# A change to a kernel

A Trainium2 kernel in Tile. Each change is traced through the code before it is run; then its result is given, and at the end why.

## The inputs

From the reference program:

~~~python
D_MODEL = 1024
BATCH = 1
SEQ = 256
DEPTH = 2
D_FF = 2816
NORM_EPS = 1e-5
CONV_W = 3
HEAD_SIZE = 64
N_HEADS = D_MODEL // HEAD_SIZE
D_DECAY_LORA = 64
D_AAA_LORA = 64
D_MV_LORA = 32
D_GATE_LORA = 160
GN_EPS = 64e-5
N_MIX = 6
N_CONV = (DEPTH + 1) // 2
N_RWKV = DEPTH // 2
N_VRES = max(N_RWKV - 1, 0)
kernel_name = "hybrid_shortconv_rwkv7_macaron"
_drawn_inputs = setup_inputs
def setup_inputs(seed: int = 0) -> dict:
    key = jax.random.key(seed)
    ks = iter(jax.random.split(key, 40))
    nrm = lambda shape, scale: jax.random.normal(next(ks), shape, jnp.float32) * scale
    uni = lambda shape, lo, hi: jax.random.uniform(next(ks), shape, jnp.float32, lo, hi)
    D, F, H, N = D_MODEL, D_FF, N_HEADS, HEAD_SIZE
    R = N_RWKV
    return {
        "x": nrm((BATCH, SEQ, D), 1.0),
        "norm_g": 1.0 + nrm((DEPTH, 3, D), 0.02),
        "final_g": 1.0 + nrm((D,), 0.02),
        "ffn_w_gu": nrm((DEPTH, 2, D, 2 * F), D ** -0.5),
        "ffn_w_d": nrm((DEPTH, 2, F, D), F ** -0.5),
        "conv_w_in": nrm((N_CONV, D, 3 * D), D ** -0.5),
        "conv_w": nrm((N_CONV, CONV_W, D), CONV_W ** -0.5),
        "conv_w_out": nrm((N_CONV, D, D), D ** -0.5),
        "rwkv_mu": uni((R, N_MIX, D), 0.0, 1.0),
        "rwkv_w_rkv": nrm((R, 3, D, D), D ** -0.5),
        "rwkv_w0": uni((R, D), -5.0, 1.0),
        "rwkv_w1": nrm((R, D, D_DECAY_LORA), D ** -0.5),
        "rwkv_w2": nrm((R, D_DECAY_LORA, D), 0.1 * D_DECAY_LORA ** -0.5),
        "rwkv_a0": nrm((R, D), 0.1),
        "rwkv_a1": nrm((R, D, D_AAA_LORA), D ** -0.5),
        "rwkv_a2": nrm((R, D_AAA_LORA, D), 0.1 * D_AAA_LORA ** -0.5),
        "rwkv_g1": nrm((R, D, D_GATE_LORA), D ** -0.5),
        "rwkv_g2": nrm((R, D_GATE_LORA, D), D_GATE_LORA ** -0.5),
        "rwkv_k_k": 0.85 + nrm((R, D), 0.02),
        "rwkv_k_a": 1.0 + nrm((R, D), 0.02),
        "rwkv_r_k": nrm((R, H, N), 0.1),
        "rwkv_ln_w": 1.0 + nrm((R, D), 0.02),
        "rwkv_ln_b": nrm((R, D), 0.02),
        "rwkv_w_o": nrm((R, D, D), D ** -0.5),
        "rwkv_v0": 1.0 + nrm((N_VRES, D), 0.1),
        "rwkv_v1": nrm((N_VRES, D, D_MV_LORA), D ** -0.5),
        "rwkv_v2": nrm((N_VRES, D_MV_LORA, D), 0.1 * D_MV_LORA ** -0.5),
    }
def setup_inputs(seed=0):
    import zlib
    import numpy as np
    out = dict(_drawn_inputs(seed))
    spreads = {}
    factors = {'final_g': 21.532,
     'rwkv_w1': 8.0,
     'rwkv_w2': 8.0,
     'rwkv_a0': 2.925,
     'rwkv_a1': 4.096,
     'rwkv_a2': 3.281,
     'rwkv_k_k': 200.0,
     'rwkv_k_a': 6.442,
     'rwkv_ln_w': 58.918,
     'rwkv_ln_b': 61.254}
    for name, (base, spread) in spreads.items():
        noise = np.random.default_rng([zlib.crc32(name.encode()), seed]).standard_normal(out[name].shape)
        drawn = base * np.exp(spread * noise) if base else spread * noise
        out[name] = __import__('jax').numpy.asarray(drawn.astype(out[name].dtype))
    for name, factor in factors.items():
        out[name] = (out[name] * factor).astype(out[name].dtype)
    return out
~~~

## The kernel

This version passes the check below. Parts that the changes do not touch are left out, as marked.

~~~python
from contextlib import ExitStack, contextmanager
import concourse.bass as bass
import concourse.tile as tile
from concourse import mybir
from concourse._compat import with_exitstack
from concourse.masks import make_identity
F32 = mybir.dt.float32
F32R = mybir.dt.float32r
AF = mybir.ActivationFunctionType
ALU = mybir.AluOpType
AX = mybir.AxisListType
T = 256
D = 1024
F = 2816
H = 16
KT = D // 128
FT = F // 128
KAPPA = 0.6065306597126334
class Trunk:
    def __init__(self, ctx, tc, bufs):
        self.tc, self.nc = tc, tc.nc
        nc = tc.nc
        self.const = ctx.enter_context(tc.tile_pool(name="const", bufs=1))
        self.rwp = ctx.enter_context(tc.tile_pool(name="rwp", bufs=1))
        self.front = ctx.enter_context(tc.tile_pool(name="front", bufs=1))
        self.trp = ctx.enter_context(tc.tile_pool(name="trp", bufs=2, space=bass.MemoryType.PSUM))
        self.raw_bufs, self.hi_bufs, self.lo_bufs = bufs
        self.fixed = self.const.tile([128, 812], F32, name="fixed")
        self.fixed_used = 0
        self.ident = self.fixed_cols(128)
        make_identity(nc, self.ident)
        self.x = self.const.tile([128, 2, D], F32, name="x")
        self.nhalf = self.fixed_cols(8)
        nc.gpsimd.memset(self.nhalf, -0.5)
    def load(self, dst, src):
        return self.tc.keep_in_program_order(self.nc.sync.dma_start(dst, src))
    def fixed_cols(self, n):
        c0 = self.fixed_used
        self.fixed_used += n
        return self.fixed[:, c0:c0 + n]
    @contextmanager
    def wide_weights(self):
        with self.tc.tile_pool(name="wp", bufs=1, reuse_waits="tile") as self.wp:
            yield
    @contextmanager
    def banks(self, **bufs):
        with self.tc.tile_pool(name="ps", bufs=1, space=bass.MemoryType.PSUM, reuse_waits="tile") as ps:
            self.ps, self.bank_bufs = ps, bufs
            yield
    def bank(self, tag, name=None):
        return self.ps.tile([128, 512], F32, tag=tag, name=name or tag, bufs=self.bank_bufs[tag])
    def mm_bank(self, name):
        return self.bank("mm", name)
    def tr_bank(self, name):
        return self.trp.tile([128, 512], F32, tag="tr", name=name, bufs=2)
    def weights(self, src, shape, name):
        nc = self.nc
        raw = self.wp.tile(shape, F32, tag="raw", name="raw_" + name, bufs=self.raw_bufs)
        if isinstance(src, tuple):
            self.load(raw[:, :, 0], src[0])
            self.load(raw[:, :, 1], src[1])
        else:
            self.load(raw, src)
        hi = self.wp.tile(shape, F32R, tag="whi", name="hi_" + name, bufs=self.hi_bufs)
        lo = self.wp.tile(shape, F32R, tag="wlo", name="lo_" + name, bufs=self.lo_bufs)
        nc.scalar.copy(hi, raw)
        nc.vector.tensor_tensor(lo, raw, hi.bitcast(F32), ALU.subtract)
        return hi, lo
    def product(self, out, xh, xl, wh, wl, start, stop):
        mm = self.nc.tensor.matmul
        mm(out, xh, wh, start=start, stop=False)
        mm(out, xh, wl, start=False, stop=False)
        mm(out, xl, wh, start=False, stop=stop)
    def split(self, hi, lo, src):
        self.nc.scalar.copy(hi, src)
        self.nc.vector.tensor_tensor(lo, src, hi.bitcast(F32), ALU.subtract)
    def wide(self, shape, name, tag="xg", bufs=3):
        return self.front.tile(shape, F32, name=name, tag=tag, bufs=bufs)
    def bcast_row(self, row, name):
# ... lines 80 to 115 stand in the diff
        for n in groups:
            ws = [self.weights(w[(k0 + kc * i) * 128:(k0 + kc * i + kc) * 128, :].rearrange("(k p) n -> p k n", p=128),
                               [128, kc, D], "o") for i in range(n)]
            for t in range(2):
                for h in range(2):
                    for i in range(n):
                        wh, wl = ws[i]
                        for j in range(kc):
                            k = k0 + kc * i + j
# ... lines 125 to 140 stand in the diff
            for c in range(FT // 2):
                ps = [self.mm_bank(f"gu{t}") for t in range(2)]
                for kh in range(2):
                    wh, wl = self.weights(tuple(wv[:, 4 * kh:4 * kh + 4, u * F + c * 256:u * F + c * 256 + 256] for u in range(2)),
                                          [128, 4, 2, 256], "gu")
                    for t in range(2):
                        ts = slice(t * 128, t * 128 + 128)
                        for j in range(4):
                            k = 4 * kh + j
                            self.product(ps[t], xh[:, k, ts], xl[:, k, ts],
                                         wh[:, j].rearrange("p u f -> p (u f)"), wl[:, j].rearrange("p u f -> p (u f)"),
                                         k == 0, k == KT - 1)
                pt = self.tr_bank("aT").rearrange("p (j t) -> p j t", j=2)
                for t in range(2):
                    s = pool.tile([128, 256], F32, name="s", tag="s", bufs=2)
                    nc.scalar.activation(s, ps[t][:, 0:256], AF.Silu, scale=rstd[t])
                    a = pool.tile([128, 256], F32, name="a", tag="a", bufs=2)
                    nc.vector.scalar_tensor_tensor(a, ps[t][:, 256:512], rstd[t], s, ALU.mult, ALU.mult)
                    for j in range(2):
# ... lines 160 to 179 stand in the diff
            wv = w_in.rearrange("(k p) f -> p k f", p=128)
            def project(cols, shape):
                ps = [self.mm_bank(f"ci{t}") for t in range(2)]
                for kh in range(2):
                    ks = slice(4 * kh, 4 * kh + 4)
                    src = [wv[:, ks, c0:c0 + n] for c0, n in cols]
                    wh, wl = self.weights(tuple(src) if len(src) > 1 else src[0], shape, "ci")
                    if len(src) > 1:
                        wh = wh.rearrange("p k u f -> p k (u f)")
                        wl = wl.rearrange("p k u f -> p k (u f)")
                    for t in range(2):
                        ts = slice(t * 128, t * 128 + 128)
                        for j in range(4):
                            k = 4 * kh + j
                            self.product(ps[t], xh[:, k, ts], xl[:, k, ts], wh[:, j], wl[:, j], k == 0, k == KT - 1)
                return ps
            for c in range(4):
                ps = project([(D + c * 256, 256), (2 * D + c * 256, 256)], [128, 4, 2, 256])
                pt = self.tr_bank("zT").rearrange("p (j t) -> p j t", j=2)
                for t in range(2):
                    s = pool.tile([128, 256], F32, name="s", tag="s", bufs=2)
                    nc.scalar.activation(s, ps[t][:, 0:256], AF.Copy, scale=rstd[t])
                    z = pool.tile([128, 256], F32, name="z", tag="z", bufs=2)
                    nc.vector.scalar_tensor_tensor(z, ps[t][:, 256:512], rstd[t], s, ALU.mult, ALU.mult)
                    for j in range(2):
                        nc.tensor.transpose(out=pt[:, j, t * 128:t * 128 + 128], in_=z[:, j * 128:(j + 1) * 128],
                                            identity=self.ident)
                for j in range(2):
                    k = 2 * c + j
                    nc.vector.tensor_scalar(cT[:, k], pt[:, j], cw[:, 2, k:k + 1], None, op0=ALU.mult)
                    nc.vector.scalar_tensor_tensor(cT[:, k, 1:], pt[:, j, :T - 1], cw[:, 1, k:k + 1], cT[:, k, 1:],
                                                   ALU.mult, ALU.add)
                    nc.vector.scalar_tensor_tensor(cT[:, k, 2:], pt[:, j, :T - 2], cw[:, 0, k:k + 1], cT[:, k, 2:],
                                                   ALU.mult, ALU.add)
            for c in range(2):
                ps = project([(c * 512, 512)], [128, 4, 512])
                b = pool.tile([128, 2, 512], F32, name="b", tag="b", bufs=2)
                for t in range(2):
                    nc.scalar.activation(b[:, t], ps[t], AF.Copy, scale=rstd[t])
                for i in range(2):
                    pt = self.tr_bank("bT").rearrange("p (j t) -> p j t", j=2)
                    for t in range(2):
                        for j in range(2):
                            jj = 2 * i + j
                            nc.tensor.transpose(out=pt[:, j, t * 128:t * 128 + 128],
                                                in_=b[:, t, jj * 128:jj * 128 + 128], identity=self.ident)
                    ks = slice(4 * c + 2 * i, 4 * c + 2 * i + 2)
# ... lines 227 to 233 stand in the diff
        r0 = 0
        for src in src_list:
            s = src.rearrange("m (k p) -> (m k) p", p=128)
            self.load(v[r0:r0 + s.shape[0]], s)
            r0 += s.shape[0]
        pt = self.tr_bank("cvT")
        nc.tensor.transpose(out=pt[:, :rows], in_=v, identity=self.ident[:rows, :rows])
        vT = self.fixed_cols(rows)
        nc.vector.tensor_copy(vT, pt[:, :rows])
        return vT
    def wkv_constants(self):
        nc = self.nc
        sel = nc.gpsimd.affine_select
        def tri(op):
            m = self.fixed_cols(64)
            nc.gpsimd.memset(m, 1.0)
            for e in range(2):
                r = slice(64 * e, 64 * e + 64)
                sel(out=m[r], in_=m[r], pattern=[[1, 64]], base=0, channel_multiplier=-1, compare_op=op, fill=0.0)
            return m
        self.strict = tri(ALU.is_gt)
        self.incl = tri(ALU.is_ge)
        self.lev = {}
        for l in (1, 2, 4, 8, 16):
            self.lev[l] = m = self.fixed_cols(64)
            nc.gpsimd.memset(m, 0.0)
            for e in range(2):
                r = slice(64 * e, 64 * e + 64)
                v = m[r].rearrange("p (b h r) -> p b h r", h=2, r=l)[:, :, 0]
                nc.gpsimd.memset(v, 1.0)
                nb = 32 // l
                sel(out=v, in_=v, pattern=[[-2 * l, nb], [0, l]], base=-l, channel_multiplier=1,
                    compare_op=ALU.is_ge, fill=0.0)
                sel(out=v, in_=v, pattern=[[2 * l, nb], [0, l]], base=2 * l - 1, channel_multiplier=-1,
                    compare_op=ALU.is_ge, fill=0.0)
                sel(out=m[r], in_=m[r], pattern=[[-1, 64]], base=0, channel_multiplier=1,
                    compare_op=ALU.not_equal, fill=1.0)
        self.cum = self.fixed_cols(128)
        nc.gpsimd.memset(self.cum, 0.0)
        self.ind = self.fixed_cols(2)
        nc.gpsimd.memset(self.ind, 0.0)
        for e in range(2):
            r = slice(64 * e, 64 * e + 64)
            nc.gpsimd.tensor_copy(self.cum[r, r], self.incl[r])
            nc.gpsimd.memset(self.ind[r, e:e + 1], 1.0)
# ... lines 279 to 302 left out
    def wkv_prepare(self, pool, u, par, at, bt, kt, rt):
# ... lines 304 to 306 left out
        for i, pair in enumerate(((at, rt), (bt, kt))):
            pt = self.tr_bank("wT").rearrange("p (i q t) -> p i q t", i=2, q=2)
# ... lines 309 to 338 left out
        src = xr
        for l in (1, 2, 4, 8, 16, 32):
# ... lines 341 to 353 left out
            src = self.bank(f"xr{par}").rearrange("p (q i m) -> p q i m", q=4, i=2)
# ... lines 355 to 360 left out
    def wkv_chunk(self, pool, u, c, first, nxt, pc, y):
# ... lines 362 to 366 left out
        r1 = self.bank("r1").rearrange("p (q m) -> p q m", q=8)
        hy = self.bank("hy").rearrange("p (e q m) -> p e q m", e=2, q=4)
        both = [(p, e, slice(64 * e, 64 * e + 64)) for p in range(2) for e in range(2)]
# ... lines 370 to 372 left out
        nc.scalar.copy(rc, r1[:, 0:2])
        for p, e, re in both:
            nc.tensor.matmul(r1[re, 4 + p], tt[re, c, p], rc[re, p], start=True, stop=True)
        if not first:
            for i, (p, e, re) in enumerate(both):
                nc.tensor.matmul(hy[:, e, p], ar[:, c, p, e, e:e + 2], hvu[:, p, e], start=i == 0, stop=False)
        for e in range(2):
            re = slice(64 * e, 64 * e + 64)
            nc.vector.tensor_copy(hvu[re, :, e], r1[re, 4:6])
        for i, (p, e, re) in enumerate(both):
            nc.tensor.matmul(hy[:, e, p], s3[:, c, p, e], hvu[:, p, e], start=first and i == 0, stop=i == 3)
        for e in range(2):
            re, ro = slice(64 * e, 64 * e + 64), slice(64 - 64 * e, 128 - 64 * e)
            if nxt is not None:
                nc.vector.tensor_tensor(nxt[re, :, e], hy[re, e, 0:2], pc[re].unsqueeze(2).broadcast_to([64, 2, 64]),
                                        ALU.mult)
            nc.scalar.copy(self.tokens(y, c, e), hy[ro, e, 0:2])
    def narrow(self, src, shape, name, i):
        nc = self.nc
        raw = self.rwp.tile(shape, F32, tag="raw", name="raw_" + name, bufs=2)
        self.load(raw, src)
        lo = self.rwp.tile(shape, F32R, tag="wlo", name="lo_" + name, bufs=2)
        hi = self.rwp.tile(shape, F32R, tag="whi", name="hi_" + name, bufs=3)
# ... lines 396 to 405 stand in the diff
            gT = cp.tile([128, 2, T], F32, name="gT")
            lora = []
            for n in "wa":
                lT = cp.tile([65, T], F32, name=n + "T")
                nc.vector.memset(lT[64:65], 1.0)
                o = cp.tile([65, D], F32, name=n + "2")
                lora.append((lT, o))
            krv = {}
            def project(q, n, bank):
                wv = prm["w_rkv"]["rkv".index(n)].rearrange("(k p) f -> p k f", p=128)
                ps = self.bank(bank).rearrange("p (t n) -> p t n", t=2)
                xh, xl = xs[n]
                for k0 in (0, 4):
                    wh, wl = self.narrow(wv[:, k0:k0 + 4, q * 256:q * 256 + 256], [128, 4, 256], n, k0 // 4)
                    for t in range(2):
                        ts = slice(t * 128, t * 128 + 128)
                        for k in range(k0, k0 + 4):
                            self.product(ps[:, t], xh[:, k, ts], xl[:, k, ts], wh[:, k - k0], wl[:, k - k0],
                                         k == 0 and t == 0, k == KT - 1 and t == 1)
# ... lines 425 to 451 stand in the diff
            ts = slice(t * 128, t * 128 + 128)
            nc.vector.tensor_tensor(xx[:, :, ts], hT[:, :, ts], h0[:, :, ts], ALU.subtract)
        def mix(i, k0, n):
            m = pool.tile([128, n, T], F32, name="xs", bufs=3)
            for k in range(k0, k0 + n):
                nc.vector.scalar_tensor_tensor(m[:, k - k0], xx[:, k], mu[:, i, k:k + 1], h0[:, k],
                                               ALU.mult, ALU.add)
            return m
        def mix_split(i, n):
# ... lines 461 to 467 stand in the diff
            ps = [self.mm_bank("l") for _ in outs]
            for k0 in range(0, KT, 2):
                m = mix(i, k0, 2)
                for j in range(2):
                    c0 = 0
                    for z, o in zip(ps, outs):
                        wd = o.shape[0]
                        nc.tensor.matmul(z[:wd, 0:T], ws[:, k0 + j, c0:c0 + wd], m[:, j], start=k0 + j == 0,
# ... lines 476 to 494 stand in the diff
        self.load(g2[0], prm["g2"][0:128])
        self.load(g2[1][0:32], prm["g2"][128:160])
        hd = lambda z: z.rearrange("p (h j) -> p h j", j=64)
        bc = lambda z: z.unsqueeze(2).broadcast_to([128, 4, 64])
        T2 = lambda name, b=1: pool.tile([128, 256], F32, name=name, bufs=b)
        s4 = lambda name, b=2: pool.tile([128, 4], F32, name=name, bufs=b)
        rows, us, o = {}, [], {}
        def row_tile(q, names):
            tl = self.wide([128, len(names), 256], "rows")
            for i, n in enumerate(names):
                self.load(tl[:, i], prm[n][q * 256:q * 256 + 256].partition_broadcast(128))
                rows[q, n] = tl[:, i]
        def start(n):
            q, t = divmod(n, 2)
            ts, cs = slice(t * 128, t * 128 + 128), slice(q * 256, q * 256 + 256)
            if t == 0:
                row_tile(q, ("k_k", "k_a", "r_k"))
                row_tile(q, ("ln_w", "ln_b"))
            u = dict(ar=self.ar[n % 3], bon=s4("bon", 4), hvu=[])
            us.append(u)
            u["s3"] = pool.tile([128, 2, 2, 2, 2, 64], F32, name="s3", bufs=3)
            k, r, v = (krv[q, i][:, t] for i in "krv")
            P, iP, PP, kk, b, am = (T2(i) for i in ("P", "iP", "PP", "kk", "b", "am"))
            sa = pool.tile([128, 2, 256], F32, name="sa")
            z = self.tr_bank("z").rearrange("p (i n) -> p i n", i=2)
            for i, (lT, w2) in enumerate(lora):
                nc.tensor.matmul(z[:, i], lT[:, ts], w2[:, cs], start=True, stop=True)
            nc.scalar.activation(sa, z, AF.Tanh, scale=0.5)
            nc.vector.tensor_scalar(sa, sa, 0.5, 0.5, op0=ALU.mult, op1=ALU.add)
            s, a = sa[:, 0], sa[:, 1]
            cp = self.tr_bank("cum")
# ... lines 526 to 529 left out
            tt(PP, cp[:, 0:256], s, ALU.subtract)
            nc.scalar.activation(P, cp[:, 0:256], AF.Exp, scale=-KAPPA)
            nc.scalar.activation(iP, cp[:, 0:256], AF.Exp, scale=KAPPA)
# ... lines 533 to 537 left out
            ss, rn = s4("ss4"), s4("rn4")
# ... lines 539 to 543 left out
            nc.vector.scalar_tensor_tensor(am, a, 1.0, rows[q, "k_a"], ALU.subtract, ALU.mult)
# ... lines 545 to 550 left out
            nc.gpsimd.tensor_tensor(am, am, rows[q, "r_k"], ALU.mult)
            nc.vector.tensor_reduce(u["bon"], hd(am), AX.X, ALU.add)
            for c in range(2):
                h = pool.tile([128, 2, 2, 64], F32, name="hvu", bufs=6)
                for e in range(2):
                    nc.scalar.copy(h[64 - 64 * e:128 - 64 * e, :, e], self.tokens(v, c, e))
                u["hvu"].append(h)
            self.wkv_prepare(pool, u, n % 2, PP, b, iP, P)
        def chain(n):
            u = us[n]
            u["y"] = T2("y", 2)
            for c in range(2):
                nxt = u["hvu"][1] if c == 0 else us[n + 1]["hvu"][0] if n % 2 == 0 else None
                self.wkv_chunk(pool, u, c, n % 2 == 0 and c == 0, nxt, u["pc"].rearrange("p (q c) -> p q c", q=2)[:, :, c],
                               u["y"])
        def finish(n):
            q, t = divmod(n, 2)
            ts, cs = slice(t * 128, t * 128 + 128), slice(q * 256, q * 256 + 256)
            u, v, y = us[n], krv[q, "v"][:, t], us[n]["y"]
            s1, s2, rn = s4("s1"), s4("s2"), s4("rn4")
            bv = T2("bv")
            nc.vector.tensor_reduce(s1, hd(y), AX.X, ALU.add)
            nc.vector.tensor_scalar(s1, s1, 1.0 / 64, None, op0=ALU.mult)
            tt(hd(y), hd(y), bc(s1), ALU.subtract)
            nc.scalar.activation(bv, y, AF.Square)
            nc.vector.tensor_reduce(s2, hd(bv), AX.X, ALU.add)
            nc.vector.tensor_scalar(s2, s2, 1.0 / 64, 64e-5, op0=ALU.mult, op1=ALU.add)
            nc.gpsimd.tensor_tensor(rn, s2, self.nhalf[:, 0:4], ALU.pow)
            tt(hd(y), hd(y), bc(rn), ALU.mult)
            tt(y, y, rows[q, "ln_w"], ALU.mult)
            nc.gpsimd.tensor_tensor(hd(bv), hd(v), bc(u["bon"]), ALU.mult)
            nc.gpsimd.tensor_tensor(bv, bv, rows[q, "ln_b"], ALU.add)
            tt(y, y, bv, ALU.add)
            gp = self.tr_bank("g")[:, 0:256]
            nc.tensor.matmul(gp, gT[:, 0, ts], g2[0][:, cs], start=True, stop=False)
            nc.tensor.matmul(gp, gT[0:32, 1, ts], g2[1][0:32, cs], start=False, stop=True)
            tt(y, y, gp, ALU.mult)
            if t == 0:
                o[q] = [pool.tile([128, 2, T], F32R, name="o" + p, bufs=2) for p in "hl"]
            pt = self.tr_bank("oT").rearrange("p (k t) -> p k t", k=4)[:, 0:2]
# ... lines 591 to 613 stand in the diff
                    start(n + 2)
                finish(n)
            for f in fill[n]:
                if isinstance(f, tuple):
# ... lines 618 to 641 stand in the diff
def kernel(**inputs):
    import numpy as np
    import concourse.bacc as bacc
    from concourse.bass_utils import run_bass_kernel_spmd
    nc = bacc.Bacc("TRN2", target_bir_lowering=False, num_devices=1)
    arrays, args = {}, []
    for name in _INS:
        a = np.ascontiguousarray(inputs[name])
        arrays[f"in_{name}_dram"] = a
        args.append(nc.dram_tensor(f"in_{name}_dram", a.shape, mybir.dt.from_np(a.dtype), kind="ExternalInput").ap())
    args.append(nc.dram_tensor("out_0_dram", (1, T, D), F32, kind="ExternalOutput").ap())
    with tile.TileContext(nc, schedule_with_timeline_sim=True) as tc:
        trunk_kernel(tc, *args)
    r = run_bass_kernel_spmd(nc, [arrays], core_ids=[0])
    return r.results[0]["out_0_dram"]
~~~

## The check

Each version is built for the chip and then run in the instruction-level simulator with its race detector on. The run must end, and the outputs must be finite and agree with the reference within bounds. A version can fail by a data race, a semaphore race, a deadlock, NaN or inf, wrong values, a read of memory that it has not written, or a refusal by the build. The simulator fills memory that was never written with NaN and refuses most reads of bytes that still belong to an earlier tile. Tile gives a tile its slot at its first write; tiles of one tag take their slots in the order in which the code first writes them, while other ready work may be reordered; a deadlock over slots is found when the kernel is built.

## Change 1, to the kernel above

~~~diff
--- before.py
+++ after.py
@@ -80,36 +80,79 @@
         g = self.wide([128, D], name, "g", 2)
         self.load(g, row.partition_broadcast(128))
         return g
-    def rstd_of(self, t):
+    def halves(self, t):
         nc, pool = self.nc, self.front
         junk = self.wide([128, D], "junk")
-        ss = pool.tile([128, 1], F32, name="ss", tag="ss", bufs=2)
-        nc.scalar.activation(junk, self.x[:, t], AF.Square, accum_out=ss)
-        ms = pool.tile([128, 1], F32, name="ms", tag="ms", bufs=2)
-        nc.vector.tensor_scalar(ms, ss, 1.0 / D, 1e-5, op0=ALU.mult, op1=ALU.add)
-        rs = pool.tile([128, 1], F32, name="rs", tag="rs", bufs=4)
-        nc.gpsimd.tensor_tensor(rs, ms, self.nhalf[:, 0:1], ALU.pow)
-        return rs
-    def norm_T(self, g):
-        nc = self.nc
+        ss = pool.tile([128, 2], F32, name="ss", tag="ss", bufs=2)
+        def half(h):
+            hs = slice(h * 512, h * 512 + 512)
+            nc.scalar.activation(junk[:, hs], self.x[:, t, hs], AF.Square, accum_out=ss[:, h:h + 1])
+        def rstd():
+            ms = pool.tile([128, 1], F32, name="ms", tag="ms", bufs=2)
+            nc.vector.tensor_tensor(ms, ss[:, 0:1], ss[:, 1:2], ALU.add)
+            nc.vector.tensor_scalar(ms, ms, 1.0 / D, 1e-5, op0=ALU.mult, op1=ALU.add)
+            rs = pool.tile([128, 1], F32, name="rs", tag="rs", bufs=4)
+            nc.gpsimd.tensor_tensor(rs, ms, self.nhalf[:, 0:1], ALU.pow)
+            return rs
+        return half, rstd
+    def norm_T(self, g_row):
+        nc = self.nc
+        g = self.bcast_row(g_row, "g")
         xh = self.front.tile([128, KT, T], F32R, name="xh")
         xl = self.front.tile([128, KT, T], F32R, name="xl")
-        rstd = []
-        for t in range(2):
-            xg = self.wide([128, D], "xg")
-            for h in range(2):
-                hs = slice(h * 512, h * 512 + 512)
-                nc.vector.tensor_tensor(xg[:, hs], self.x[:, t, hs], g[:, hs], ALU.mult)
-                pt = self.tr_bank(f"xT{t}{h}")
-                for j in range(4):
-                    nc.tensor.transpose(out=pt[:, j * 128:(j + 1) * 128],
-                                        in_=xg[:, h * 512 + j * 128:h * 512 + (j + 1) * 128],
-                                        identity=self.ident)
-                ks, ts = slice(4 * h, 4 * h + 4), slice(t * 128, t * 128 + 128)
-                self.split(xh[:, ks, ts], xl[:, ks, ts], pt.rearrange("p (k t) -> p k t", k=4))
-            rstd.append(self.rstd_of(t))
-        return xh, xl, rstd
-    def project_out(self, ah, al, kt, w, alpha, groups, kc=2):
+        rstd, now = [], {}
+        def step(t, h):
+            if h == 0:
+                now["xg"] = self.wide([128, D], "xg")
+                now["sq"] = self.halves(t)
+            xg, (half, rs) = now["xg"], now["sq"]
+            hs = slice(h * 512, h * 512 + 512)
+            nc.vector.tensor_tensor(xg[:, hs], self.x[:, t, hs], g[:, hs], ALU.mult)
+            pt = self.tr_bank(f"xT{t}{h}")
+            for j in range(4):
+                nc.tensor.transpose(out=pt[:, j * 128:(j + 1) * 128],
+                                    in_=xg[:, h * 512 + j * 128:h * 512 + (j + 1) * 128], identity=self.ident)
+            ks, ts = slice(4 * h, 4 * h + 4), slice(t * 128, t * 128 + 128)
+            self.split(xh[:, ks, ts], xl[:, ks, ts], pt.rearrange("p (k t) -> p k t", k=4))
+            half(h)
+            if h == 1:
+                rstd.append(rs())
+        return step, (xh, xl, rstd)
+    def norm_out(self, g_row, out):
+        nc = self.nc
+        g = self.bcast_row(g_row, "g")
+        now = {}
+        def step(t, h):
+            if h == 0:
+                now["sq"] = self.halves(t)
+            half, rstd = now["sq"]
+            half(h)
+            if h == 1:
+                rs = rstd()
+                y = self.wide([128, D], "y")
+                for i in range(2):
+                    hs = slice(i * 512, i * 512 + 512)
+                    nc.vector.scalar_tensor_tensor(y[:, hs], self.x[:, t, hs], rs, g[:, hs], ALU.mult, ALU.mult)
+                    nc.sync.dma_start(out[0, t * 128:t * 128 + 128, hs], y[:, hs])
+        return step, None
+    def norm_rows(self, g_row):
+        nc = self.nc
+        g = self.bcast_row(g_row, "g")
+        now, xn = {}, []
+        def step(t, h):
+            if h == 0:
+                now["sq"] = self.halves(t)
+            half, rstd = now["sq"]
+            half(h)
+            if h == 1:
+                rs = rstd()
+                y = self.wide([128, D], "xn")
+                for i in range(2):
+                    hs = slice(i * 512, i * 512 + 512)
+                    nc.vector.scalar_tensor_tensor(y[:, hs], self.x[:, t, hs], rs, g[:, hs], ALU.mult, ALU.mult)
+                xn.append(y)
+        return step, xn
+    def project_out(self, ah, al, kt, w, alpha, groups, step, kc=2):
         nc = self.nc
         acc = [[self.mm_bank(f"acc{t}{h}") for h in range(2)] for t in range(2)]
         k0 = 0
@@ -125,16 +168,15 @@
                             ts, hs = slice(t * 128, t * 128 + 128), slice(h * 512, h * 512 + 512)
                             self.product(acc[t][h], ah[:, k, ts], al[:, k, ts], wh[:, j, hs], wl[:, j, hs],
                                          k == 0, k == kt - 1)
+                    if k0 + kc * n == kt:
+                        xs = self.x[:, t, hs]
+                        nc.vector.scalar_tensor_tensor(xs, acc[t][h], alpha, xs, ALU.mult, ALU.add)
+                        step(t, h)
             k0 += kc * n
-        for t in range(2):
-            for h in range(2):
-                xs = self.x[:, t, h * 512:h * 512 + 512]
-                nc.vector.scalar_tensor_tensor(xs, acc[t][h], alpha, xs, ALU.mult, ALU.add)
-    def ffn(self, g_row, w_gu, w_d):
+    def ffn(self, normed, w_gu, w_d, follow):
         nc, tc = self.nc, self.tc
         with tc.tile_pool(name="ffn", bufs=1, reuse_waits="tile") as pool, self.banks(mm=6):
-            g = self.bcast_row(g_row, "g")
-            xh, xl, rstd = self.norm_T(g)
+            xh, xl, rstd = normed
             ah = pool.tile([128, FT, T], F32R, name="ah")
             al = pool.tile([128, FT, T], F32R, name="al")
             wv = w_gu.rearrange("(k p) f -> p k f", p=128)
@@ -160,20 +202,13 @@
                         nc.tensor.transpose(out=pt[:, j, t * 128:t * 128 + 128], in_=a[:, j * 128:(j + 1) * 128],
                                             identity=self.ident)
                 self.split(ah[:, 2 * c:2 * c + 2], al[:, 2 * c:2 * c + 2], pt)
-            self.project_out(ah, al, FT, w_d, 0.5, [1, 2, 2, 2, 2, 2])
-    def final(self, g_row, out):
-        nc, tc = self.nc, self.tc
-        g = self.bcast_row(g_row, "gf")
-        for t in range(2):
-            rs = self.rstd_of(t)
-            y = self.wide([128, D], "y")
-            nc.vector.scalar_tensor_tensor(y, self.x[:, t], rs, g, ALU.mult, ALU.mult)
-            nc.sync.dma_start(out[0, t * 128:t * 128 + 128, :], y)
-    def conv(self, g_row, w_in, cw, w_out):
+            step, out = follow()
+            self.project_out(ah, al, FT, w_d, 0.5, [1, 2, 2, 2, 2, 2], step)
+        return out
+    def conv(self, normed, w_in, cw, w_out, follow):
         nc, tc = self.nc, self.tc
         with tc.tile_pool(name="conv", bufs=1, reuse_waits="tile") as pool, self.banks(mm=6):
-            g = self.bcast_row(g_row, "g")
-            xh, xl, rstd = self.norm_T(g)
+            xh, xl, rstd = normed
             uh = pool.tile([128, KT, T], F32R, name="uh")
             ul = pool.tile([128, KT, T], F32R, name="ul")
             cT = pool.tile([128, KT, T], F32, name="cT")
@@ -227,7 +262,9 @@
                     u = pool.tile([128, 2, T], F32, name="u", tag="u", bufs=2)
                     nc.vector.tensor_tensor(u, pt, cT[:, ks], ALU.mult)
                     self.split(uh[:, ks], ul[:, ks], u)
-            self.project_out(uh, ul, KT, w_out, 1.0, [1, 1, 1, 1])
+            step, out = follow()
+            self.project_out(uh, ul, KT, w_out, 1.0, [1, 1, 1, 1], step)
+        return out
     def channel_vectors(self, rows, src_list):
         nc = self.nc
         v = self.const.tile([rows, 128], F32, name="cvec")
@@ -396,10 +433,21 @@
         nc.scalar.copy(hi, raw)
         (nc.gpsimd if i % 2 else nc.vector).tensor_tensor(lo, raw, hi.bitcast(F32), ALU.subtract)
         return hi, lo
-    def rwkv(self, g_row, mu, prm):
+    def mixed_lora(self, mu, w1, a1):
+        nc = self.nc
+        w = self.rwp.tile([128, KT, 128], F32, tag="raw", name="wa1", bufs=2)
+        for i, src in enumerate((w1, a1)):
+            self.load(w[:, :, 64 * i:64 * i + 64], src.rearrange("(k p) n -> p k n", p=128))
+        prev = self.rwp.tile([128, KT, 128], F32, tag="whi", name="wprev", bufs=3)
+        here = self.rwp.tile([128, KT, 128], F32, tag="wlo", name="where", bufs=2)
+        for i in range(2):
+            for k in range(KT):
+                cs = slice(64 * i, 64 * i + 64)
+                nc.gpsimd.tensor_scalar(prev[:, k, cs], w[:, k, cs], mu[:, 3 + i, k:k + 1], None, op0=ALU.mult)
+        nc.gpsimd.tensor_tensor(here, w, prev, ALU.subtract)
+        return here, prev
+    def rwkv(self, xn, mu, wa1, prm, follow):
         nc, tc = self.nc, self.tc
-        self.wkv_constants()
-        g = self.bcast_row(g_row, "g")
         with tc.tile_pool(name="rwkv", bufs=1, reuse_waits="tile") as cp:
             xs = {n: [cp.tile([128, KT, T], F32R, name=f"x{n}{p}") for p in "hl"] for n in "rv"}
             xs["k"] = [self.front.tile([128, KT, T], F32R, name="x" + p) for p in "hl"]
@@ -425,27 +473,32 @@
                 krv[q, n] = cp.tile([128, 2, 256], F32, name="p" + n, bufs=3 if n == "v" else 2)
                 nc.scalar.copy(krv[q, n], ps)
             with tc.tile_pool(name="rwkvA", bufs=1, reuse_waits="tile") as pool, self.banks(mm=6):
-                self.rwkv_inputs(pool, g, mu, prm, xs, lora, gT, project)
+                self.rwkv_inputs(pool, xn, mu, wa1, prm, xs, lora, gT, project)
                 self.wkv_static(cp)
             with tc.tile_pool(name="rwkvB", bufs=1, reuse_waits="tile") as pool, \
                     self.banks(G=1, xr0=1, xr1=1, r1=1, hy=1, pj=1):
-                self.rwkv_heads(pool, prm, krv, lora, gT, project)
-    def rwkv_inputs(self, pool, g, mu, prm, xs, lora, gT, project):
+                out = self.rwkv_heads(pool, prm, krv, lora, gT, project, follow)
+        return out
+    def rwkv_inputs(self, pool, xn, mu, wa1, prm, xs, lora, gT, project):
         nc = self.nc
         hT = pool.tile([128, KT, T + 1], F32, name="hT")
         nc.vector.memset(hT[:, :, 0:1], 0.0)
+        wa = self.mm_bank("wa")
         for t in range(2):
-            rs = self.rstd_of(t)
-            xg = self.wide([128, D], "xn")
             for h in range(2):
-                hs = slice(h * 512, h * 512 + 512)
-                nc.vector.scalar_tensor_tensor(xg[:, hs], self.x[:, t, hs], rs, g[:, hs], ALU.mult, ALU.mult)
                 pt = self.tr_bank("hT")
                 for j in range(4):
                     nc.tensor.transpose(out=pt[:, j * 128:(j + 1) * 128],
-                                        in_=xg[:, h * 512 + j * 128:h * 512 + (j + 1) * 128], identity=self.ident)
+                                        in_=xn[t][:, h * 512 + j * 128:h * 512 + (j + 1) * 128], identity=self.ident)
                 nc.scalar.copy(hT[:, 4 * h:4 * h + 4, 1 + t * 128:129 + t * 128],
                                pt.rearrange("p (k t) -> p k t", k=4))
+            for i, w in enumerate(wa1):
+                for k in range(KT):
+                    t0 = t * 128 + 1 - i
+                    nc.tensor.matmul(wa[:, t * 128:t * 128 + 128], w[:, k], hT[:, k, t0:t0 + 128],
+                                     start=i + k == 0, stop=i == 1 and k == KT - 1)
+        nc.scalar.activation(lora[0][0][0:64], wa[0:64, 0:T], AF.Tanh)
+        nc.scalar.copy(lora[1][0][0:64], wa[64:128, 0:T])
         h0 = hT[:, :, 1:T + 1]
         xx = pool.tile([128, KT, T], F32, name="xx")
         for t in range(2):
@@ -461,7 +514,7 @@
             xh, xl = xs[n]
             for k0 in range(0, KT, 2):
                 self.split(xh[:, k0:k0 + 2], xl[:, k0:k0 + 2], mix(i, k0, 2))
-        def lora_in(i, w, outs, func):
+        def lora_in(i, w, outs):
             n = w.shape[1]
             ws = pool.tile([128, KT, n], F32, name=f"l{i}")
             self.load(ws, w.rearrange("(k p) n -> p k n", p=128))
@@ -476,19 +529,19 @@
                                          stop=k0 + j == KT - 1)
                         c0 += wd
             for z, o in zip(ps, outs):
-                nc.scalar.activation(o, z[:o.shape[0], 0:T], func)
+                nc.scalar.activation(o, z[:o.shape[0], 0:T], AF.Tanh, scale=0.5)
+                nc.vector.tensor_scalar(o, o, 0.5, 0.5, op0=ALU.mult, op1=ALU.add)
         mix_split(1, "k")
         project(0, "k", "mm")
-        for i, n, func in ((0, "w", AF.Tanh), (1, "a", AF.Copy)):
-            lora_in(3 + i, prm[n + "1"], [lora[i][0][0:64]], func)
+        for i, n in enumerate("wa"):
             self.load(lora[i][1][0:64], prm[n + "2"])
             self.load(lora[i][1][64:65], prm[n + "0"])
         mix_split(0, "r")
         project(0, "r", "mm")
         mix_split(2, "v")
         project(0, "v", "mm")
-        lora_in(5, prm["g1"], [gT[:, 0], gT[0:32, 1]], AF.Sigmoid)
-    def rwkv_heads(self, pool, prm, krv, lora, gT, project):
+        lora_in(5, prm["g1"], [gT[:, 0], gT[0:32, 1]])
+    def rwkv_heads(self, pool, prm, krv, lora, gT, project, follow):
         nc = self.nc
         tt = nc.vector.tensor_tensor
         g2 = self.wide([128, D], "g2a", "g", 2), self.wide([128, D], "g2b", "g", 2)
@@ -591,23 +644,29 @@
             for j in range(2):
                 nc.tensor.transpose(out=pt[:, j], in_=y[:, j * 128:(j + 1) * 128], identity=self.ident)
             self.split(o[q][0][:, :, ts], o[q][1][:, :, ts], pt)
-        def out_quarter(q):
+        def out_part(q, banks=("pj",), step=None):
             wv = prm["w_o"].rearrange("(k p) n -> p k n", p=128)
             oh, ol = o[q]
-            for h in range(2):
-                hs = slice(h * 512, h * 512 + 512)
-                wh, wl = self.narrow(wv[:, 2 * q:2 * q + 2, hs], [128, 2, 512], "o", h)
-                for t in range(2):
-                    ts = slice(t * 128, t * 128 + 128)
-                    ps = self.bank("pj")
+            ws = [self.narrow(wv[:, 2 * q:2 * q + 2, h * 512:h * 512 + 512], [128, 2, 512], "o", h) for h in range(2)]
+            for t in range(2):
+                ts = slice(t * 128, t * 128 + 128)
+                for h in range(2):
+                    hs = slice(h * 512, h * 512 + 512)
+                    ps = self.bank(banks[h % len(banks)])
                     for j in range(2):
-                        self.product(ps, oh[:, j, ts], ol[:, j, ts], wh[:, j], wl[:, j], j == 0, j == 1)
+                        self.product(ps, oh[:, j, ts], ol[:, j, ts], ws[h][0][:, j], ws[h][1][:, j], j == 0, j == 1)
                     tt(self.x[:, t, hs], self.x[:, t, hs], ps, ALU.add)
+                    if step:
+                        step(t, h)
+                yield
+        def out_quarter(q, banks=("pj",)):
+            for _ in out_part(q, banks):
+                pass
         fill = {-1: [(1, i) for i in "krv"], 0: [(2, "k")], 1: [(2, "r"), (2, "v")], 2: [(3, "k")], 3: [(3, "r"), (3, "v")],
-                4: [0], 5: [], 6: [1], 7: [2, 3]}
+                4: [0], 5: [], 6: [1]}
         start(0)
         start(1)
-        for n in range(-1, 8):
+        for n in range(-1, 7):
             if n >= 0:
                 chain(n)
                 if n < 6:
@@ -618,24 +677,42 @@
                     project(*f, "pj")
                 else:
                     out_quarter(f)
+        chain(7)
+        out_quarter(2, ("pj", "G"))
+        step, out = follow()
+        last = out_part(3, ("pj", "G"), step)
+        next(last)
+        finish(7)
+        next(last)
+        return out
 @with_exitstack
 def trunk_kernel(ctx: ExitStack, tc: tile.TileContext, x, norm_g, final_g, ffn_w_gu, ffn_w_d, conv_w_in, conv_w,
                  conv_w_out, mu, w_rkv, w0, w1, w2, a0, a1, a2, g1, g2, k_k, k_a, r_k, ln_w, ln_b, w_o, out):
     k = Trunk(ctx, tc, (3, 3, 2))
+    T_ = lambda i, j: lambda: k.norm_T(norm_g[i, j])
     for t in range(2):
-        tc.nc.sync.dma_start(k.x[:, t], x[0, t * 128:t * 128 + 128, :])
+        for h in range(2):
+            hs = slice(h * 512, h * 512 + 512)
+            k.load(k.x[:, t, hs], x[0, t * 128:t * 128 + 128, hs])
+        if t == 0:
+            step, n = T_(0, 0)()
+    for t in range(2):
+        for h in range(2):
+            step(t, h)
     with k.wide_weights():
-        k.ffn(norm_g[0, 0], ffn_w_gu[0, 0], ffn_w_d[0, 0])
+        n = k.ffn(n, ffn_w_gu[0, 0], ffn_w_d[0, 0], T_(0, 1))
+        k.wkv_constants()
         cv = k.channel_vectors(72, [mu[0], conv_w[0]]).rearrange("p (m k) -> p m k", k=KT)
-        k.conv(norm_g[0, 1], conv_w_in[0], cv[:, 6:9], conv_w_out[0])
-        k.ffn(norm_g[0, 2], ffn_w_gu[0, 1], ffn_w_d[0, 1])
-        k.ffn(norm_g[1, 0], ffn_w_gu[1, 0], ffn_w_d[1, 0])
-    k.rwkv(norm_g[1, 1], cv[:, 0:6], dict(
-        w_rkv=w_rkv[0], w0=w0, w1=w1[0], w2=w2[0], a0=a0, a1=a1[0], a2=a2[0], g1=g1[0], g2=g2[0],
-        k_k=k_k[0], k_a=k_a[0], r_k=r_k[0].rearrange("h j -> (h j)"), ln_w=ln_w[0], ln_b=ln_b[0], w_o=w_o[0]))
+        n = k.conv(n, conv_w_in[0], cv[:, 6:9], conv_w_out[0], T_(0, 2))
+        wa1 = k.mixed_lora(cv, w1[0], a1[0])
+        n = k.ffn(n, ffn_w_gu[0, 1], ffn_w_d[0, 1], T_(1, 0))
+        n = k.ffn(n, ffn_w_gu[1, 0], ffn_w_d[1, 0], lambda: k.norm_rows(norm_g[1, 1]))
+    n = k.rwkv(n, cv[:, 0:6], wa1, dict(
+        w_rkv=w_rkv[0], w0=w0, w2=w2[0], a0=a0, a2=a2[0], g1=g1[0], g2=g2[0],
+        k_k=k_k[0], k_a=k_a[0], r_k=r_k[0].rearrange("h j -> (h j)"), ln_w=ln_w[0], ln_b=ln_b[0], w_o=w_o[0]),
+        T_(1, 2))
     with k.wide_weights():
-        k.ffn(norm_g[1, 2], ffn_w_gu[1, 1], ffn_w_d[1, 1])
-    k.final(final_g, out)
+        k.ffn(n, ffn_w_gu[1, 1], ffn_w_d[1, 1], lambda: k.norm_out(final_g, out))
 _INS = ['x', 'norm_g', 'final_g', 'ffn_w_gu', 'ffn_w_d', 'conv_w_in', 'conv_w', 'conv_w_out', 'rwkv_mu', 'rwkv_w_rkv',
         'rwkv_w0', 'rwkv_w1', 'rwkv_w2', 'rwkv_a0', 'rwkv_a1', 'rwkv_a2', 'rwkv_g1', 'rwkv_g2', 'rwkv_k_k', 'rwkv_k_a',
         'rwkv_r_k', 'rwkv_ln_w', 'rwkv_ln_b', 'rwkv_w_o']
~~~

### Trace

1. Inventory of the hunks, in order.
- `rstd_of` becomes `halves(t)`: `ss` is [128,2], with two half squares into `junk` (tag "xg").
- `norm_T`, `norm_out` and `norm_rows` now take a row, load `g` through `bcast_row`, and return a `step(t, h)`.
- `project_out` runs the residual add and `step(t, h)` inside its last group.
- `ffn` and `conv` take `normed` and `follow`. `final` goes away.
- `mixed_lora` adds `wa1`, `wprev` and `where` in `rwp`, under tags raw, whi and wlo.
- `rwkv_inputs` reads `xn[t]` and makes both small LoRA products in one bank `wa`. `lora_in` keeps only the gate, with sigmoid as tanh.
- `out_quarter` becomes the generator `out_part`. The tail is `chain(7)`, quarter 2, `follow()`, half of quarter 3, `finish(7)`, then the other half.
- `trunk_kernel` loads x in halves and threads `n` through.

2. `halves`. Call t=0: `half(0)` writes junk[:, 0:512] and ss[:, 0:1], and `half(1)` writes the other halves. `rstd` adds columns 0 and 1, scales by 1/D, adds 1e-5 and takes the power. Both columns are written before they are read, and the sum equals the old single accumulation up to rounding. This closes on `accum_out=ss[:, h:h + 1]`.

3. `norm_T` at the start. `T_(0, 0)()` loads g. Step (0,0) first writes xg0 (tag "xg", slot 1), then junk0 (slot 2). Step (1,0) writes xg1 (slot 3), then junk1 in a slot that junk0 or xg0 frees after step (0,1). No cycle. `n` is the tuple (xh, xl, rstd), and `rstd` is a list filled by the steps before `ffn` indexes `rstd[t]`.

4. `project_out`, ffn groups [1,2,2,2,2,2] with kc=2. k0 runs 0, 2, 6, 10, 14, 18. `k0 + kc * n == kt` is 18+4=22, true only in the last group, and for conv 6+2=8. The add sits after the i loop, so `acc[t][h]` has had its k == kt-1 product. Does `follow()`'s new xh collide with the old one? The tag has one slot, and the old xh's last readers are the gate/up or `project` matmuls, all before `project_out`. Four acc banks of the six and two "tr" banks suffice. Closed.

5. `norm_rows` before rwkv. Tag "xg" order: junk0, xn0, junk1, xn1, where xn1 takes junk0's slot. Both xn tiles live until the transposes in `rwkv_inputs`, and nothing in between takes an "xg" tile. Its g is released before g2 is loaded.

6. `mixed_lora`. Is the algebra right? The old m is (h_prev - h)·mu + h, so w·m is (w·mu)·h_prev + (w - w·mu)·h. `prev` is w·mu with rows 3 and 4 of cv, and `here` is w - prev. In `rwkv_inputs` i=0 reads t0 = t*128+1 (current) and i=1 reads t0 = t*128 (previous). For t=0 that range begins at column 0, which the memset wrote. For t=1 it is 128..255, and columns 129 on come from that t's copies. Each tile is 8·128·4 = 4096 bytes per partition, equal to narrow's 4·256·4. GpSimd reads only SBUF here.

7. Bank `wa`. Group t=0 ends with its stop before group t=1 starts with `start=i + k == 0`. The second start clears the bank's has_written bits but not its data (the Trainium skill, PSUM page), so t=0's columns survive. Rows 0:64 give the w LoRA, rows 64:128 the a LoRA, and row 64 of each lT is the memset 1.0. Sigmoid(z) = 0.5·tanh(z/2)+0.5 matches the new gate code.

8. "xg" slots in `rwkv_heads`. Each q takes row tiles A (k_k, k_a, r_k) and B (ln_w, ln_b). When q=3 is started at n=4, A2 is released after `start(5)` and B2 after `finish(5)`. At the tail B3 alone is still needed, by `finish(7)`. xg0 and junk0 take the other two slots. No cycle here.

9. "g" slots in `rwkv_heads`. `g2 = self.wide([128, D], "g2a", "g", 2), self.wide([128, D], "g2b", "g", 2)` gives two tiles on a tag of two slots, both written by the `self.load(g2[...])` lines. Readers are `nc.tensor.matmul(gp, gT[:, 0, ts], g2[0][:, cs], ...)` and the g2[1] line, in every `finish(n)`. The first trip is finish(0), a middle one finish(3), and the last finish(7), whose q=3 reads columns 768:1024. So neither slot is free before finish(7)'s gate matmuls.

10. The tail against that. `step, out = follow()` runs `T_(1, 2)`, thus `norm_T`, thus `g = self.wide([128, D], name, "g", 2)` and its load. This third tile of tag "g" is first written by that load, which must wait for g2a's release, after finish(7)'s matmul. Is g wanted earlier? `next(last)` runs out_part(3) for t=0, with step(0,0) and step(0,1). Step (0,0) does `xg[:, hs] = x * g[:, hs]`, then writes `tr_bank("xT00")` by transposing xg. Both need g.

11. Can finish(7) be moved ahead of these, so that the release comes first? Its layer-norm work on y needs nothing from g, and B3 and its krv values are present. Its gate product writes `gp = self.tr_bank("g")[:, 0:256]`, a tile of tag "tr" in `trp`. The same tag holds xT00 and xT01, which the code writes earlier. Tiles of one tag are first written in code order, so gp cannot get its slot before xT00 and xT01 have. Having two tr slots does not help, as the order binds even when one is free.

12. The cycle: g's load waits for a "g" slot, which waits for finish(7)'s gate matmuls. Those wait for gp's turn on "tr", behind xT00. xT00 waits for xg, and xg waits for g's load. Does a different "g" slot break it? g2b's last reader is the second gate matmul of the same finish(7), `g2[1][0:32, cs]`, on the same gp. Both slots are inside the cycle, and it does not depend on timing.

13. Remaining places. Bank tag "G" exists in `banks(G=1, ...)`, and out_part alternates "pj" and "G" after `chain(7)`. xh for the last ffn reuses xs["k"]'s slot, free after `project(3, "k")`. o[3] for t=0 is written by finish(6) and for t=1 by finish(7), before the second `next(last)`. `norm_out` needs g after the rwkv phase, so it has no such hold. `wkv_constants` only moves, so `fixed` holds the same columns.

14. Weighing. The arithmetic and bank use close. The one fault is the third "g" tile needed while g2a and g2b are still to be read behind a later "tr" tile. It is certain on every schedule and is met while slots are assigned at build. The forecast is a deadlock over slots.

Verdict before the run: it deadlocks (chance of passing: 4 in 100).

### Result

The version deadlocked.

~~~text
DeadlockException: Deadlock detected!
Tile g_7847 (needed by I-7848, InstDMACopy from kernel.py::36) is waiting for a slot of tag 'g' (without tag= or offset=, a tile's tag is its name) of pool 'front' (bufs=2); all of that tag's slots are held by g2a_5133, g2b_5134.
If the tiles on a line above must be live at the same time, raise bufs= for their tag or give some of them another tag.
  line 730, in kernel: with tile.TileContext(nc, schedule_with_timeline_sim=True) as tc:
~~~

## Trying a fix

Steps 9 to 12 found this fault. The message's g_7847 is the gain tile that `T_(1, 2)` loads, and g2a_5133 and g2b_5134 hold both slots of tag 'g' (bufs=2) until `finish(7)`. A repair needs a slot free earlier. Tag "raw" of `rwp` supplies it without reordering the tail or adding bytes.

~~~diff
--- before.py
+++ after.py
@@ -77,6 +77,9 @@
     def wide(self, shape, name, tag="xg", bufs=3):
         return self.front.tile(shape, F32, name=name, tag=tag, bufs=bufs)
-    def bcast_row(self, row, name):
-        g = self.wide([128, D], name, "g", 2)
+    def bcast_row(self, row, name, pool=None):
+        if pool is None:
+            g = self.wide([128, D], name, "g", 2)
+        else:
+            g = pool.tile([128, D], F32, tag="raw", name=name, bufs=2)
         self.load(g, row.partition_broadcast(128))
         return g
@@ -96,7 +99,7 @@
             return rs
         return half, rstd
-    def norm_T(self, g_row):
-        nc = self.nc
-        g = self.bcast_row(g_row, "g")
+    def norm_T(self, g_row, g_pool=None):
+        nc = self.nc
+        g = self.bcast_row(g_row, "g", g_pool)
         xh = self.front.tile([128, KT, T], F32R, name="xh")
         xl = self.front.tile([128, KT, T], F32R, name="xl")
@@ -711,5 +714,5 @@
         w_rkv=w_rkv[0], w0=w0, w2=w2[0], a0=a0, a2=a2[0], g1=g1[0], g2=g2[0],
         k_k=k_k[0], k_a=k_a[0], r_k=r_k[0].rearrange("h j -> (h j)"), ln_w=ln_w[0], ln_b=ln_b[0], w_o=w_o[0]),
-        T_(1, 2))
+        lambda: k.norm_T(norm_g[1, 2], k.rwp))
     with k.wide_weights():
         k.ffn(n, ffn_w_gu[1, 1], ffn_w_d[1, 1], lambda: k.norm_out(final_g, out))
~~~

The gain tile is 4096 bytes per partition, the size of the existing "raw" tiles, so no pool grows. Its slot comes free once quarter 2's weights are split. It then stays until `step(1, 1)`, leaving one slot through which quarter 3's two raw tiles pass in turn, since each is released by its own split. The step's transposes no longer wait for `finish(7)`. The remaining risk is a second fault behind this one, in the left-out lines or in the values of the new LoRA path. Chance of passing: 82 in 100.

The patched version passed the check.

The pass confirms that the build finds slots for the whole tail and that the values agree; the patched version was not run on a chip. The patch cures the fault and keeps the overlap with `finish(7)`. It gives up one of the two "raw" slots while the gain is live, so quarter 3's two raw loads pass through the other. Moving `finish(7)` ahead of the first step should also mend it, at the cost of that overlap.

## Why change 1 failed

The rule is the check's own: a tile gets its slot at its first write, which needs a slot that no tile still to be read holds, and tiles of one tag are first written in code order.

Before the change, the last `ffn` loaded its gain only after `rwkv` had returned. `finish(7)` had then been written in full, so both "g" tiles could be released, and no transpose of the next norm stood ahead of its gate sums on "tr".

On a chip. The build stops while the instructions are being ordered, so no program exists and nothing reaches a chip.

The trace in hindsight. Steps 9 to 12 decided it, and they hold: two "g" slots both read until `finish(7)`, a third "g" tile wanted earlier, and the "tr" order that keeps `finish(7)` from moving ahead. Recounted: last group 18+4=22 and 6+2=8; `mixed_lora` tiles 8·128·4 = 4096 bytes; `finish(7)` has q=3, columns 768:1024.

The message confirms the two holders of tag "g". It does not print the "tr" part of the cycle, which rests on the printed order rule. The patched version keeps the same tail order, so its pass settles the doubts of steps 4 to 8 about the residual add, the `wa` bank, the LoRA algebra and the "xg" slots, as far as the simulator checks them.

To carry over. When a change prefetches a tile for the next phase ahead of the current phase's last step, count the slots of its tag still held by tiles which that last step reads, and check whether that step must also queue behind the new phase's tiles on another shared tag, as `finish(7)` does on "tr".
